# A change to a kernel

A Trainium2 kernel in raw Bass. Each change is traced through the code before it is run; then its result is given, and at the end why.

## The inputs

From the reference program:

~~~python
D_MODEL = 1024
BATCH = 1
SEQ = 1024
DEPTH = 2
N_A = max(1, DEPTH // 2)
N_B = DEPTH - N_A
D_RNN = 1280
RNN_BLOCKS = 10
RNN_BW = D_RNN // RNN_BLOCKS
CONV_WIDTH = 4
LRU_C = 8.0
N_HEADS = 8
QK_NOPE = 128
QK_ROPE = 64
V_DIM = 128
KV_RANK = 256
Q_RANK = 384
ROPE_THETA = 10000.0
Q_BLOCK = 128
ATTN_SCALE = (QK_NOPE + QK_ROPE) ** -0.5
EPS = 1e-6
DA_HEADS = 8
DA_HEAD_DIM = 64
DA_WIDTH = DA_HEADS * 2 * DA_HEAD_DIM
SSD_WIDTH = D_MODEL
SSD_HEAD_DIM = 64
SSD_HEADS = SSD_WIDTH // SSD_HEAD_DIM
SSD_GROUPS = 2
SSD_STATE = 128
SSD_CONV = 4
SSD_CHUNK = 128
SSD_CONV_DIM = SSD_WIDTH + 2 * SSD_GROUPS * SSD_STATE
SW_HEADS = 16
SW_KV_HEADS = 2
SW_GQ = SW_HEADS // SW_KV_HEADS
SW_HEAD_DIM = 64
SW_WIDTH = SW_HEADS * SW_HEAD_DIM
SW_KV_WIDTH = SW_KV_HEADS * SW_HEAD_DIM
WINDOW = 128
EPS_2 = 1e-5
N_EVEN = (DEPTH + 1) // 2
N_ODD = DEPTH // 2
EVEN_IN = 4 * DA_WIDTH + SSD_WIDTH + SSD_CONV_DIM + SSD_HEADS
ODD_IN = 2 * SW_WIDTH + 2 * SW_KV_WIDTH
def setup_inputs(seed=0):
    out = dict(first_inputs(seed))
    for name, value in second_inputs(seed + 1).items():
        if name != "x":
            out[name + "_2"] = value
    return out
def setup_inputs(seed=0):
    import zlib
    import numpy as np
    out = dict(_drawn_inputs(seed))
    spreads = {}
    factors = {'norm_a': 4.263,
     'b_rg': 8.0,
     'b_ig': 8.0,
     'norm_kv': 8.0,
     'kv_norm': 8.0,
     'norm_b': 8.0,
     'q_norm': 8.0,
     'norm_a_2': 2.871,
     'conv_b_a_2': 3.682,
     'ssd_norm_a_2': 4.879,
     'lambda_q1_a_2': 4.699,
     'lambda_k1_a_2': 8.0,
     'subln_a_2': 8.0,
     'norm_c_2': 8.0,
     'b_in_c_2': 5.678,
     'final_norm_2': 22.661,
     'd_skip_a_2': 7.371,
     'sinks_c_2': 36.39}
    for name, (base, spread) in spreads.items():
        noise = np.random.default_rng([zlib.crc32(name.encode()), seed]).standard_normal(out[name].shape)
        drawn = base * np.exp(spread * noise) if base else spread * noise
        out[name] = __import__('jax').numpy.asarray(drawn.astype(out[name].dtype))
    for name, factor in factors.items():
        out[name] = (out[name] * factor).astype(out[name].dtype)
    return out
~~~

## The kernel

This version passes the check below. Parts that the changes do not touch are left out, as marked.

~~~python
from contextlib import ExitStack
import numpy as np
import concourse.bass as bass
from concourse import mybir
from concourse.alu_op_type import AluOpType as ALU
F32 = mybir.dt.float32
F32R = mybir.dt.float32r
ACT = mybir.ActivationFunctionType
AX = mybir.AxisListType
P = 128
S = 1024
HALF = 512
# ... lines 13 to 15 left out
QG = 2 * P
RNN_TILES = 10
# ... lines 18 to 20 left out
DA_SCALE = 64.0 ** -0.5
# ... lines 22 to 24 left out
SW_PAIRS = 8
EPS1, EPS2 = 1e-6, 1e-5
BIG = 1e30
# ... lines 28 to 46 left out
class Core:
# ... lines 48 to 51 left out
    def sem(self, name):
        return self.ctx.enter_context(self.nc.semaphore(name))
    def sems(self, prefix, names):
        s = {n: self.nc.alloc_semaphore(name=f"{prefix}_{n}") for n in names.split()}
        self.stage_sems += s.values()
        return s
# ... lines 58 to 63 left out
        self.sp = self.pe = self.act = self.dve = self.pool = None
    def sync(self, program):
        self.sp = program
# ... lines 67 to 104 left out
def bank(ap, n):
    return ap[:, n * HALF:(n + 1) * HALF]
def as_f32(ap):
    return ap.bitcast(F32)
class Tile:
    def __init__(self, j0, h, per, i):
        self.slot = (j0 + h) % 2
        self.before = (j0 + h) // 2 + (per // 2) * i
        self.first = isinstance(self.before, int) and self.before == 0
def load_ahead(sp, k, j0, h, per, i, further=0, shift=None):
# ... lines 115 to 119 left out
def split_hi(act, k, t, width=DT * P):
    act.wait_ge(k.w_loaded[t.slot], t.before * 16 + 16)
    if not t.first:
        act.wait_ge(k.tile_done[t.slot], t.before)
    act.activation(k.w_hi_sb[:, t.slot, 0:width], k.w_raw[:, t.slot, 0:width],
                   ACT.Copy).then_inc(k.w_hi[t.slot], 1)
def split_lo(dve, k, t, width=DT * P):
    dve.wait_ge(k.w_hi[t.slot], t.before + 1)
    dve.tensor_tensor(k.w_lo_sb[:, t.slot, 0:width], k.w_raw[:, t.slot, 0:width],
                      as_f32(k.w_hi_sb[:, t.slot, 0:width]), ALU.subtract).then_inc(k.w_lo[t.slot], 1)
# ... lines 130 to 132 left out
    return pe.matmul(out, w_lo, x_hi, start=False, stop=last)
def wait_tile(pe, k, t):
    pe.wait_ge(k.w_lo[t.slot], t.before + 1)
    if not t.first:
        pe.wait_ge(k.acc_free[t.slot], t.before)
# ... lines 138 to 150 left out
def stats_pe_sum(pe, k, s, b, ss, inv, squares_sum=None):
    sq = k.stat_sq if squares_sum is None else squares_sum
# ... lines 153 to 166 left out
def stats_dve(dve, k, s, b, ss, eps):
    v, sd, r, u = (k.stat[:, n, :] for n in range(4))
# ... lines 169 to 180 left out
def begin(k, e, x_t, const, vec, factor, ahead):
# ... lines 182 to 185 left out
    sq = e.enter_context(nc.sbuf_tensor("begin_sq", [P, 2, S], F32))
# ... lines 187 to 269 left out
class Begun:
    def __init__(self, k, prefix, y0, raw, totals):
        self.k, self.y0, self.raw, self.totals = k, y0, raw, totals
        self.j0, self.split = k.tile, 0
        self.s = k.sems(prefix, " ".join(f"in{n}" for n in range(len(raw))) + " hi lo")
    def tile(self, q):
        return Tile(self.j0, q, 2, 0)
    def load(self, sp, d):
        n = len(self.raw)
        if d >= n:
            sp.wait_ge(self.s["lo"], d - n + 1)
        sp.dma_start(self.raw[d % n], self.k.y_dram[self.y0 + d][:, half(0)]).then_inc(self.s[f"in{d % n}"], 16)
    def high(self, act, d, y=None):
        k, n = self.k, len(self.raw)
        if y is None:
            act.wait_ge(self.s[f"in{d % n}"], 16 * (d // n) + 16)
            y = self.raw[d % n]
        act.activation(k.xh[:, d, half(0)], y, ACT.Copy).then_inc(self.s["hi"], 1)
    def low(self, dve, d, y=None):
        k, n = self.k, len(self.raw)
        if y is None:
            y = self.raw[d % n]
        dve.wait_ge(self.s["hi"], d + 1)
        dve.tensor_tensor(k.xl[:, d, half(0)], y, as_f32(k.xh[:, d, half(0)]), ALU.subtract).then_inc(self.s["lo"], 1)
# ... lines 294 to 305 left out
def project_halves(k, c, prefix, y0, kts, after, out=None, gain=None, begun=None, own=None):
# ... lines 307 to 319 left out
    def sb(name, shape, dt=F32):
        return c.enter_context(nc.sbuf_tensor(prefix + "_" + name, shape, dt))
# ... lines 322 to 330 left out
    sq = own["sq"] if "sq" in own else sb("sq", [P, 4, HALF])
# ... lines 332 to 336 left out
    if double:
        sum2 = own["sum2"] if "sum2" in own else sb("sum2", [P, S])
        sq2 = own["sq2"] if "sq2" in own else sb("sq2", [P, 4, HALF])
        gg, st = sb("gg", [P, DT]), sb("st", [P, 6, QT])
# ... lines 341 to 349 left out
        begun.load_rest = load_rest
# ... lines 351 to 357 left out
    done = RNN_TILES if ahead_ is not None else 0
    block = Stage()
    high = [k.xh[:, d, :] for d in range(DT)] + [x2h[:, d, :] for d in range(extra)]
    low = [k.xl[:, d, :] for d in range(DT)] + [x2l[:, d, :] for d in range(extra)]
# ... lines 362 to 365 left out
    def tile(q):
        return Tile(j0, q, 2, 0)
# ... lines 368 to 378 left out
        at = HALF + 16 * h + HS * n
# ... lines 380 to 410 left out
    def operand_high(act, q):
# ... lines 412 to 416 left out
        else:
            act.activation(high[d][:, half(h)], y, ACT.Identity,
                           scale=k.vec[:, VEC[gain] + d:VEC[gain] + d + 1]).then_inc(s["hi"], 1)
# ... lines 420 to 439 left out
        ahead_.high, ahead_.low = operand_high, operand_low
# ... lines 441 to 472 left out
    def _(pe):
        def part(q, kt):
            t = tile(q)
            if kt < DT:
                w = slice(kt * P, (kt + 1) * P)
                w_hi, w_lo = k.w_hi_sb[:, t.slot, w], k.w_lo_sb[:, t.slot, w]
            else:
                w = slice((kt - DT) * P, (kt - DT + 1) * P)
                w_hi, w_lo = w2h[:, q % 2, w], w2l[:, q % 2, w]
# ... lines 482 to 486 left out
                pe.wait_ge(s["one"], tiles)
# ... lines 488 to 521 left out
        def product(q, kt, n):
            t = tile(q)
            w = slice(kt * P, (kt + 1) * P)
            return three_passes(pe, bank(k.acc[:, t.slot, :], n), k.w_hi_sb[:, t.slot, w],
                                k.w_lo_sb[:, t.slot, w], bank(k.xh[:, kt, :], n), bank(k.xl[:, kt, :], n),
# ... lines 527 to 533 stand in the diff
                            pe.wait_ge(s["lo"], kt + 1)
                        mm = part(q, kt)
                    mm.then_inc(k.tile_done[tile(q).slot], 1)
            rest = kts - (2 if done else 4)
# ... lines 538 to 549 left out
        for q in range(2, tiles - end):
            if q < 4 and (begun is not None or done):
                pe.wait_ge(k.w_lo[tile(q).slot], tile(q).before + 1)
# ... lines 553 to 604 left out
    def _(act):
# ... lines 606 to 625 left out
        for q in range(tiles - end):
# ... lines 627 to 642 left out
            if double:
                if q >= ring:
                    act.wait_ge(s["sum2"], q - ring + 2)
                act.activation(sq2[:, q % ring, :], resid(q), ACT.Square,
                               scale=k.vec[:, VEC["final1"] + q % DT:VEC["final1"] + q % DT + 1]
# ... lines 648 to 698 left out
    def _(dve):
# ... lines 700 to 703 left out
        def statistics(h):
            at = slice(HS * h, HS * h + HS)
            dve.wait_ge(s["ss"], h + 1)
            if not double:
                v, sd, r, u = (k.stat[:, n, at] for n in range(4))
# ... lines 709 to 727 left out
        def scaled(h, d):
# ... lines 729 to 734 left out
                dve.tensor_tensor(to, x, factors(h), ALU.mult).then_inc(s["scaled"], 1)
# ... lines 736 to 778 left out
        def quarter_factor(c):
            v, sd, r, u = (k.stat[:, n, quarter_stats[c]] for n in range(4))
# ... lines 781 to 853 left out
class Ahead:
    count = 6
    def __init__(self, k, c):
        def sb(name, shape, dt=F32):
            return c.enter_context(k.nc.sbuf_tensor("out_a_" + name, shape, dt))
# ... lines 859 to 862 left out
def rglru(k, d, const, rows, ahead, factor):
# ... lines 864 to 869 left out
    def sb(name, cols=S, dt=F32):
        return d.enter_context(nc.sbuf_tensor("rnn_" + name, [P, cols], dt))
# ... lines 872 to 886 left out
    def g_tile(b):
        return Tile(j0, 1, 2, b)
# ... lines 889 to 959 left out
    def _(act):
        def front(b):
# ... lines 962 to 968 left out
            act.activation(conv_x(b), u[:, 3:S + 3], ACT.Identity, scale=col("conv_w", 30 + b),
                           bias=col("conv_b", b)).then_inc(s["conv"], 1)
        def reset_input(b):
            act.wait_ge(s["rg_done"], b + 1)
            act.activation(thr[:, :], gates[0], ACT.Tanh, scale=0.5, bias=col("b_rg", b)).then_inc(s["thr"], 1)
            if b:
# ... lines 975 to 980 stand in the diff
            g = g_tile(b)
            if b == last:
                act.wait_ge(s["g_front"], 1)
                for q in range(4):
                    ahead.high(act, q)
                split_hi(act, k, g_tile(b + 1))
            if b == last:
                reset_input(b)
                ahead.high(act, 4)
# ... lines 990 to 996 stand in the diff
                for q in range(5, ahead.count):
                    ahead.high(act, q)
            if b == 0:
                act.wait_ge(s["lam_sum"], 4)
                act.activation(k.small[:, 3:5], k.small[:, 0:2], ACT.Exp).then_inc(s["lam"], 1)
# ... lines 1002 to 1006 left out
            act.activation(a[:, :], thr[:, :], ACT.Exp, scale=k.decay[:, 0, b:b + 1],
# ... lines 1008 to 1021 left out
    def _(dve):
# ... lines 1023 to 1029 left out
                dve.tensor_scalar(k.vec[:, at], k.vec[:, at], 0.5, None, ALU.mult).then_inc(s["half"], 1)
# ... lines 1031 to 1063 left out
                                              in1=conv_x(b), op0=ALU.mult, op1=ALU.add))
        dve.memset(u[:, 0:3], 0.0).then_inc(s["edge"], 1)
# ... lines 1066 to 1071 stand in the diff
            dve.wait_ge(k.tile_done[g.slot], g.before + 1)
            if b:
                dve.wait_ge(s["y"], b)
            if b == last:
                split_lo(dve, k, g_tile(b + 1))
                for q in range(2):
                    ahead.low(dve, q)
            dve.tensor_tensor(sg[:, :], k.acc[:, g.slot, :], factor[:, :], ALU.mult
                              ).then_inc(k.acc_free[g.slot], 1)
            if b == last:
                for q in (2, 3):
                    ahead.low(dve, q)
            dve.wait_ge(s["tg"], b + 1)
# ... lines 1085 to 1091 stand in the diff
                lambda_sums()
            dve.wait_ge(s["thi"], b + 1)
            dve.scalar_tensor_tensor(out=bi[:, :], in0=thi[:, :], scalar=1.0, in1=conv_x(b),
                                     op0=ALU.add, op1=ALU.mult).then_inc(s["bi"], 1)
            if b == last:
                for q in range(4, ahead.count):
                    ahead.low(dve, q)
# ... lines 1099 to 1151 left out
def att_keys(t):
    return P * (t + 1)
# ... lines 1154 to 1173 left out
def mla_inputs(k, c, ka, kb, rope, tables):
# ... lines 1175 to 1181 left out
    def sb(name, shape):
        return c.enter_context(nc.sbuf_tensor("mlai_" + name, shape, F32))
    ckv, cq = sb("ckv", [P, KV_KT, S]), sb("cq", [P, Q_KT, S])
    sq, sum_q = sb("sq", [P, 2, S]), sb("sum_q", [P, S])
    t12 = c.enter_context(nc.sbuf_tensor("mlai_t12", [64, 2, S], F32))
# ... lines 1187 to 1191 left out
    def tile(h):
        return Tile(j0, h, 2, 0)
# ... lines 1194 to 1350 left out
    for n, done in ((0, k.positional), (1, k.w_loaded[t.slot])):
        sp.dma_start(k.w_raw[:, t.slot, 0:Q_KT * P].rearrange("p (t c) -> p t c", c=P)[:, :, HD * n:HD * n + HD],
                     k.stream[row + 4 * n].rearrange("p (t c) -> p t c", c=P)[:, 0:Q_KT, 0:HD]).then_inc(done, 16)
def mla_heads(k, c, ka, kb, rope, ready, kept):
# ... lines 1355 to 1360 left out
    s = k.sems("mlah", "ra rb qah qal qh kh vtr vals gate stored s_full top shifted exp rec p pt pth pv y")
    def sb(name, shape, dt=F32):
        return c.enter_context(nc.sbuf_tensor("mlah_" + name, shape, dt))
# ... lines 1364 to 1371 left out
    pth = [sb("pth0", [P, QT - 2, QG]), sb("pth1", [P, QT, QG])]
    probs = (k.stat_sq, k.stat_diag)
# ... lines 1374 to 1380 stand in the diff
    last = MLA_HEADS - 1
    def start(b):
# ... lines 1383 to 1385 left out
    def tile(name, b):
        return Tile(j0, index(name, b), 2, 0)
# ... lines 1388 to 1394 left out
    def _(sp):
        def load(n):
            t = Tile(j0, n, 2, 0)
            if n < len(tiles) and tiles[n][0] == "r":
                load_positional(sp, k, t, row0 + 4 * tiles[n][1] + MLA_ROWS["r"])
                return
            row = 4 * tiles[n][1] + MLA_ROWS[tiles[n][0]] if n < len(tiles) else 4 * MLA_HEADS + n - len(tiles)
            sp.wait_ge(k.w_lo[t.slot], t.before)
            sp.dma_start(k.w_raw[:, t.slot, :], k.stream[row0 + row]).then_inc(k.w_loaded[t.slot], 16)
# ... lines 1404 to 1433 left out
    def _(pe):
# ... lines 1435 to 1460 left out
        def scores(b, t, between=None):
# ... lines 1462 to 1468 left out
            nk, par = att_keys(t), b % 2
# ... lines 1470 to 1515 left out
        for b in range(MLA_HEADS):
            more = b < last
# ... lines 1518 to 1559 left out
    def _(act):
        def exp(b, t):
            nk = att_keys(t)
# ... lines 1563 to 1565 left out
        def split(name, b):
# ... lines 1567 to 1585 left out
        def values(b):
            for j in range(2):
                act.wait_ge(s["vtr"], 2 * b + j + 1)
                act.activation(bank(v, j), slots[j], ACT.Copy).then_inc(s["vals"], 1)
        split("r", 0)
        act.wait_ge(k.tile_done[tile("v", 0).slot], tile("v", 0).before + 1)
        split("q", 0)
        evacuate("v", 0)
        evacuate("r", 0)
        split("k", 0)
        evacuate("q", 0)
        rotated(0)
        split("v", 1)
        evacuate("k", 0)
        split("q", 1)
        for sem, value in kept:
            act.wait_ge(sem, value)
        exp(0, 0)
# ... lines 1604 to 1629 stand in the diff
                    odd = b % 2
                    if t == 1 and odd:
                        split("q", b + 1)
                    if t == 2:
                        if odd:
                            evacuate("r", b + 1)
                        split("k", b + 1)
# ... lines 1637 to 1648 left out
    def _(dve):
        def maximum(b, t):
            N = QT * b + t
            st = k.att[:, :, t % 2, 0:1]
# ... lines 1653 to 1655 left out
            dve.tensor_scalar(st[:, 1, :], st[:, 0, :], -MLA_SCALE, None, ALU.mult).then_inc(s["shifted"], 1)
        def norm(b, t):
            N = QT * b + t
            st = k.att[:, :, t % 2, 0:1]
# ... lines 1660 to 1673 left out
        def split(name, b):
# ... lines 1675 to 1680 left out
        def rotate(b, part):
            t, at = tile("r", b - b % 2), 64 * (b % 2)
            turned, raw = t12[:, 0, :], t12[:, 1, :]
# ... lines 1684 to 1711 left out
        for b in range(MLA_HEADS):
            more = b < last
            for t in range(QT):
# ... lines 1715 to 1729 left out
                if more:
                    if t == 1 and odd:
                        split("q", b + 1)
                    if t == 2:
                        split("k", b + 1)
                    if (3 <= t <= 5 and odd) or (1 <= t <= 4 and not odd):
                        rotate(b + 1, t - 1 - odd)
                    if t == 6:
# ... lines 1738 to 1750 stand in the diff
                    if t == 2 and odd:
                        rotate(b + 1, 0)
                    if t == 4 + odd:
                        split("v", b + 2)
                    if t == 6:
# ... lines 1756 to 1762 stand in the diff
           "tmp": pth[1][:, :, :].rearrange("p (n a) q -> p n (a q)", n=4),
           "sum2": pth[0][:, 0:4, :].rearrange("p a q -> p (a q)"),
           "free": ((s["pv"], 4 * MLA_HEADS), (begun.s["lo"], DT))}
# ... lines 1766 to 1770 left out
def differential_attention(k, d, tables):
    nc = k.nc
# ... lines 1773 to 1786 stand in the diff
    proj = k.acc[:, 0, :]
    slots, out_v = (bank(k.acc[:, 1, :], 0), bank(k.acc[:, 1, :], 1)), k.acc[:, 1, HALF:HALF + QG]
# ... lines 1789 to 1797 left out
    def g_tile(b):
        return Tile(j0, 3, per, b)
# ... lines 1800 to 1802 left out
    def _(sp):
        sp.dma_start(o[64:128, 0, :], tables[1][64:128, :]).then_inc(s["tab_q"], 16)
        sp.dma_start(g[64:128, :], tables[2][64:128, :]).then_inc(s["tab_k"], 16)
        load_ahead(sp, k, j0, 2, per, 0, shift=shift)
# ... lines 1807 to 1818 left out
    def _(pe):
# ... lines 1820 to 1830 left out
                mm.then_inc(s["half"] if n == 0 else k.tile_done[t.slot], 1)
# ... lines 1832 to 1842 left out
        def scores(b, t):
            nk = att_keys(t)
            if t == 0:
                pe.wait_ge(k.acc_free[q_tile(b).slot], q_tile(b).before + 1)
                if not b:
                    pe.wait_ge(s["kbr"], 2)
                pe.wait_ge(s["qbr"], b + 1)
                pe.wait_ge(s["freed"], place("k", b))
            if t == 4:
                pe.wait_ge(k.acc_free[k_tile(b).slot], k_tile(b).before + 1)
                if b:
                    pe.wait_ge(s["y_out"], 2 * b)
            for m in range(2):
                if t:
                    pe.wait_ge(s["exp"], 2 * (QT * b + t - 1) + m + 1)
                elif b:
                    pe.wait_ge(s["exp"], 2 * QT * b)
                for at in range(0, nk, HALF):
# ... lines 1861 to 1869 stand in the diff
            pe.wait_ge(s["p"], QT * b + t + 1)
            if t == 0:
                pe.wait_ge(s["vals"], 2 * b + 2)
            else:
                pe.wait_ge(s["pth"], PIECES * b + piece_at(t - 1) + 1)
            for n, at, w in pieces(t):
                if at:
                    pe.wait_ge(s["pth"], PIECES * b + piece_at(t))
# ... lines 1878 to 1881 left out
                mm.then_inc(s["pt"], 1)
        def values(b, g_):
            pe.wait_ge(s["pth"], PIECES * b + (piece_at(2 * g_ + 2) if g_ < 3 else PIECES))
# ... lines 1885 to 1943 left out
                if n and kt == 3:
                    turn_output(last)
# ... lines 1946 to 1951 stand in the diff
    @block.scalar
    def _(act):
        def value_half(b, n):
# ... lines 1955 to 1959 left out
            act.activation(bank(vt, n), bank(proj, n), ACT.Copy).then_inc(s["freed"] if n == 0 else k.acc_free[t.slot], 1)
# ... lines 1961 to 1980 left out
        def values(b):
            if b:
                act.wait_ge(s["pv"], 4 * b)
            for j in range(2):
                act.wait_ge(s["vtr"], 2 * b + j + 1)
                act.activation(bank(v, j), slots[j], ACT.Copy).then_inc(s["vals"], 1)
        def gate(b, n):
            t = g_tile(b)
            if n == 0:
                act.wait_ge(s["half"], place("g", b))
                if b:
                    act.wait_ge(s["y_out"], 2 * b)
                else:
                    act.wait_ge(s["kbr"], 2)
            else:
                act.wait_ge(k.tile_done[t.slot], t.before + 1)
            act.activation(bank(g, n), bank(proj, n), ACT.Tanh, scale=0.5).then_inc(s["tanh"], 1)
        def exp(b, t):
            nk = att_keys(t)
            for m in range(2):
# ... lines 2001 to 2007 stand in the diff
            act.wait_ge(s["pv"], 4 * b + g_ + 1)
# ... lines 2009 to 2011 left out
        def squares(b, g_):
            act.wait_ge(s["y"], 4 * b + g_ + 1)
            for t in (2 * g_, 2 * g_ + 1):
                if b or t:
                    act.wait_ge(s["sq"], QT * b + t)
                act.activation(squared[:, :], o[:, b % 2, t * P:(t + 1) * P], ACT.Square,
                               accum_out=ssq[:, t:t + 1]).then_inc(s["sq"], 1)
        def root(b):
            act.wait_ge(s["v"], b + 1)
            act.activation(k.stat[:, 1, :], k.stat[:, 0, :], ACT.Sqrt).then_inc(s["sd"], 1)
# ... lines 2022 to 2069 left out
    def _(dve):
        def queries(b, n, src):
            t = q_tile(b)
            for m in range(2):
# ... lines 2074 to 2078 left out
                elif m == 1 and b:
                    ins.then_inc(s["freed"], 1)
        def keys(b, n):
            t = k_tile(b)
            for m in range(2):
                dve.wait_ge(s["kac"], 4 * b + 2 * n + m + 1)
                kk = first_keys[64 * m:64 * m + 64, :] if not b and not n else bank(proj[64 * m:64 * m + 64, :], n)
                ins = dve.tensor_tensor(bank(kb[0:64, m, :], n), kk,
                                        as_f32(bank(ka[0:64, m, :], n)), ALU.subtract)
                if m == 1:
                    ins.then_inc(s["freed"] if n == 0 else k.acc_free[t.slot], 1)
        def gate(b, n):
            t = g_tile(b)
            dve.wait_ge(s["tanh"], 2 * b + n + 1)
            dve.scalar_tensor_tensor(out=bank(g, n), in0=bank(g, n), scalar=1.0, in1=bank(proj, n), op0=ALU.add,
                                     op1=ALU.mult).then_inc(s["freed"] if n == 0 else k.acc_free[t.slot], 1)
        def maximum(b, t):
# ... lines 2096 to 2105 stand in the diff
            link = Link(dve, s["rec"], 4 * QT, b)
            link.n = 4 * t
            dve.wait_ge(s["exp"], 2 * (QT * b + t) + 1)
            link(dve.reciprocal(st[:, 3, 0:1], st[:, 2, 0:1]))
            link(dve.tensor_scalar(probs[0][:, 0:nk], probs[0][:, 0:nk], st[:, 3, 0:1], None, ALU.mult))
            dve.wait_ge(s["exp"], 2 * (QT * b + t) + 2)
            link(dve.reciprocal(st[:, 3, 1:2], st[:, 2, 1:2]))
            link(dve.tensor_tensor(st[:, 3, 1:2], st[:, 3, 1:2], k.neg_lam[:, :], ALU.mult))
            if t:
                dve.wait_ge(s["pt"], PIECES * b + piece_at(t))
            elif b:
                dve.wait_ge(s["pt"], PIECES * b)
            dve.scalar_tensor_tensor(out=both[:, 0:nk], in0=probs[1][:, 0:nk], scalar=st[:, 3, 1:2],
                                     in1=probs[0][:, 0:nk], op0=ALU.mult, op1=ALU.add).then_inc(s["p"], 1)
        def statistics(b):
            v_, sd, r, u = (k.stat[:, n, :] for n in range(4))
            dve.wait_ge(s["sq"], QT * b + QT)
            dve.tensor_scalar(v_, ssq[:, :], 1.0 / P, EPS2, ALU.mult, ALU.add).then_inc(s["v"], 1)
            dve.wait_ge(s["sd"], b + 1)
            newton(Link(dve, s["chain"], 5, b), dve, v_, sd, r, u)
            mine = o[:, b % 2, :].rearrange("p (t c) -> p t c", c=P)
            dve.scalar_tensor_tensor(out=mine, in0=mine, scalar=0.5 * (1 - LAMBDA_INIT),
                                     in1=r.unsqueeze(2).to_broadcast([P, QT, P]), op0=ALU.mult, op1=ALU.mult
                                     ).then_inc(s["scaled"], 1)
        def finish(b):
            dve.wait_ge(s["turned"], b + 1)
            for n in range(2):
# ... lines 2133 to 2138 stand in the diff
        queries(0, 0, k.acc[:, 1, :])
        dve.tensor_scalar(qb[64:128, 1, :], o[64:128, 0, :], first, None, ALU.mult).then_inc(s["qbr"], 1)
        queries(0, 1, k.acc[:, 1, :])
        keys(0, 0)
        split_lo(dve, k, g_tile(0))
# ... lines 2144 to 2168 left out
                dve.tensor_scalar(rows_, as_f32(rows_), 0.5, None, ALU.mult).then_inc(s["qbr"], 1)
# ... lines 2170 to 2193 left out
class Chunks:
    def __init__(self, k, c):
# ... lines 2196 to 2200 left out
        def sb(name, shape):
            return c.enter_context(nc.sbuf_tensor("ssd_" + name, shape, F32))
# ... lines 2203 to 2206 left out
        self.btok, self.cbm, self.st = sb("btok", [P, QG]), sb("cbm", [P, 2, P]), sb("st", [P, 2, 5, 2])
# ... lines 2208 to 2281 left out
        act.activation(ef, ef, ACT.Relu, scale=-1.0).then_inc(self.s["e2"], 1)
        act.wait_ge(self.s["e2"], b + 1)
        act.activation(ef, ef, ACT.Exp, scale=-1.0).then_inc(self.s["e"], 1)
def conv_tiles(k, m):
# ... lines 2286 to 2300 left out
        def tile(i, h):
            if not isinstance(i, int):
                load_ahead(sp, k, j0, h, 2, i, shift=m.shift)
            sp.wait_ge(s["y"], 2 * i + h + 1)
            sp.dma_start(k.g_dram[bass.ds(2 * i + h, 1)].rearrange("a p c -> (a p) c"), y[:, :]
                         ).then_inc(s["stored"], 16)
# ... lines 2307 to 2316 left out
    def _(act):
        def tile(i, h):
            t, b = Tile(j0, h, 2, i), 2 * i + h
            act.wait_ge(k.tile_done[t.slot], t.before + 1)
            if not isinstance(i, int) or h:
                act.wait_ge(s["y"], b)
            act.activation(u[:, 3:S + 3], k.acc[:, t.slot, :], ACT.Copy)
            act.activation(xc[:, :], k.acc[:, t.slot, :], ACT.Identity,
                           scale=k.vec[:, bass.ds(VEC["conv_w2"] + 36 + b, 1)],
                           bias=k.vec[:, bass.ds(VEC["conv_b2"] + b, 1)]).then_inc(k.acc_free[t.slot], 1)
            if not isinstance(i, int) or h:
                split_hi(act, k, Tile(j0, h + 2, 2, i))
            act.wait_ge(s["taps"], 3 * b + 3)
            act.activation(tg[:, :], xc[:, :], ACT.Tanh).then_inc(s["tanh"], 1)
# ... lines 2331 to 2336 left out
        def tile(i, h):
            t, b = Tile(j0, h, 2, i), 2 * i + h
            dve.wait_ge(k.acc_free[t.slot], t.before + 1)
            link = Link(dve, s["taps"], 3, b)
            for tap in (2, 1, 0):
                link(dve.scalar_tensor_tensor(out=xc[:, :], in0=u[:, tap:tap + S],
                                              scalar=k.vec[:, bass.ds(VEC["conv_w2"] + 12 * tap + b, 1)],
                                              in1=xc[:, :], op0=ALU.mult, op1=ALU.add))
            if not isinstance(i, int) or h:
                split_lo(dve, k, Tile(j0, h + 2, 2, i))
            dve.wait_ge(s["tanh"], b + 1)
            if not isinstance(i, int) or h:
                dve.wait_ge(s["stored"], 16 * b)
            dve.scalar_tensor_tensor(out=y[:, :], in0=tg[:, :], scalar=1.0, in1=xc[:, :],
                                     op0=ALU.add, op1=ALU.mult).then_inc(s["y"], 1)
# ... lines 2352 to 2355 left out
def step_sizes_and_z(k, m):
# ... lines 2357 to 2366 left out
    x, neg, mag, e, u, v, p, da, cs, cst = (wk[:, n, :] for n in range(10))
# ... lines 2368 to 2382 left out
        def tile(i, h):
            t = z_tile(i, h)
            load_ahead(sp, k, j0, 1 + h, 2, i, shift=m.shift)
            sp.wait_ge(k.acc_free[t.slot], t.before + 1)
            sp.dma_start(k.z_dram[bass.ds(2 * i + h, 1)].rearrange("a p c -> (a p) c"), z[:, h, :]
                         ).then_inc(s[f"stored{h}"], 16)
# ... lines 2389 to 2395 left out
        load_ahead(sp, k, j0, 0, 2, 0, shift=m.shift)
# ... lines 2397 to 2403 left out
        def tile(i, h):
            t = z_tile(i, h)
            wait_tile(pe, k, t)
            for kt in range(DT):
                mm = multiply_part(pe, k, t, k.acc[:, t.slot, :], kt, DT)
                if 2 * i + h == Z_TILES - 1:
                    if kt < DT - 1:
                        mm.then_inc(s["read"], 1)
                    if kt == 4:
                        pe.wait_ge(k.acc_free[z6.slot], z6.before + 1)
                        m.turn_x(pe, 0)
            mm.then_inc(k.tile_done[t.slot], 1)
# ... lines 2416 to 2435 left out
        def tile(i, h):
            t = z_tile(i, h)
            split_hi(act, k, Tile(j0, 2 + h, 2, i))
            if 2 * i + h == Z_TILES - 1:
                for d in range(DT - 1):
                    act.wait_ge(s["read"], d + 1)
                    m.operand_high(act, d)
                    if d == 4:
                        m.x_by_token(act, 0)
            act.wait_ge(k.tile_done[t.slot], t.before + 1)
            if 2 * i + h == Z_TILES - 1:
                m.operand_high(act, DT - 1)
            act.wait_ge(s[f"stored{h}"], 16 * i)
            act.activation(z[:, h, :], k.acc[:, t.slot, :], ACT.Copy).then_inc(k.acc_free[t.slot], 1)
# ... lines 2450 to 2460 left out
        def tile(i, h):
            split_lo(dve, k, Tile(j0, 2 + h, 2, i))
            if 2 * i + h == Z_TILES - 1:
                for d in range(DT):
                    m.operand_low(dve, d)
# ... lines 2466 to 2498 left out
def ssd_chunks(k, m):
    j0 = k.tile
    k.tile += DT
    s, tab, xbc, e, zc, dg, btok, cbm, st = m.s, m.tab, m.xbc, m.e, m.zc, m.dg, m.btok, m.cbm, m.st
# ... lines 2503 to 2513 left out
        at = slice(0, SSD_HEADS) if g is None else slice(g * SSD_HEADS // 2, (g + 1) * SSD_HEADS // 2)
        col = tab[:, b, n, at]
        return col.unsqueeze(2).to_broadcast([P, SSD_HEADS if g is None else SSD_HEADS // 2, HD])
    def tile(j):
        return Tile(j0, j, 2, 0)
# ... lines 2519 to 2527 left out
        load_ahead(sp, k, j0, 0, 2, 0, shift=m.shift)
# ... lines 2529 to 2642 left out
    def _(act):
# ... lines 2644 to 2652 left out
        def squares(b):
            act.wait_ge(s["yy"], b + 1)
            for g in range(2):
                act.activation(tz[:, g * HALF:(g + 1) * HALF], yy[:, b % 2, g * HALF:(g + 1) * HALF], ACT.Square,
                               accum_out=st[:, b % 2, 0, g:g + 1]).then_inc(s["sq"], 1)
# ... lines 2658 to 2707 left out
    def _(dve):
# ... lines 2709 to 2726 left out
        def norm(b):
            v, sd, r, u = (st[:, b % 2, n, :] for n in range(1, 5))
# ... lines 2729 to 2791 left out
def window_attention(k, c, d, const):
# ... lines 2793 to 2796 left out
    s = k.sems("sw", "table sinks kah kac kal kbc vtr vhi vals qah qal slope graw tanh gate s_full top "
                     "sinkd exp sum rec p pt pth ptl pv y stored")
    def sb(name, shape, dt=F32R):
        return c.enter_context(nc.sbuf_tensor("sw_" + name, shape, dt))
    v_hi, v_lo = sb("v_hi", [P, S]), sb("v_lo", [P, S])
    bias = sb("bias", [P, 2, 2, 3 * P], F32)
    dist, less_sink = sb("dist", [P, 3 * P], F32), sb("less_sink", [P, 2 * SW_PAIRS], F32)
    pth, ptl = sb("pth", [P, 2, 2 * QG]), sb("ptl", [P, 2, 2 * QG])
    probs = sb("probs", [P, 2, 2, QG], F32)
    g = sb("g", [P, S], F32)
    st = sb("st", [P, 2, 8, 2], F32)
    y, tg, vt = k.stat_sq, k.stat_diag, g
    raw = sb("raw", [P, 4, HALF], F32)
    ka, kb, qa = (d.enter_context(nc.sbuf_tensor("sw_" + name, shape, F32R)) for name, shape in
                  (("ka", [P, 2, S]), ("kb", [P, 2, S]), ("qa", [P, 2, 2, S])))
# ... lines 2812 to 2818 stand in the diff
    first_q = k.aux[:, 1, :]
    def q_tile(i, par):
        return Tile(j0, 2 + 2 * par, per, i)
    def g_tile(i, par):
        return Tile(j0, 3 + 2 * par, per, i)
    def rows(e):
        return slice(64 * e, 64 * e + 64)
    def pairs(eng, pair):
        for p in range(SW_PAIRS):
            pair(p // 2, p % 2, p == SW_PAIRS - 1)
    @block.sync
    def _(sp):
# ... lines 2831 to 2834 left out
        def pair(i, par, last):
            if not last:
# ... lines 2837 to 2844 stand in the diff
            sp.wait_ge(s["y"], 2 * QT * (p + 1))
            dst = k.y_dram[p] if isinstance(p, int) else k.y_dram[bass.ds(p, 1)].rearrange("a p c -> (a p) c")
            sp.dma_start(dst, y[:, :]).then_inc(s["stored"], 16)
        pairs(sp, pair)
        sp.wait_ge(s["stored"], 16 * SW_PAIRS)
    def pe_scores(pe, p, par, n, t_q):
        N = QT * p + n
        if not (isinstance(N, int) and N < 2):
            pe.wait_ge(s["top"], 2 * (N - 1))
# ... lines 2854 to 2861 left out
        mm.then_inc(s["s_full"], 1)
# ... lines 2863 to 2933 left out
    def act_slopes(act, p, par):
        for e in range(2):
            act.activation(bias[:, par, e, :], dist[:, :], ACT.Copy,
                           scale=k.row[:, bass.ds(ROW["slopes8"] + 2 * p + e, 1)]).then_inc(s["slope"], 1)
# ... lines 2938 to 2944 left out
    def _(act):
# ... lines 2946 to 2958 left out
        act.wait_ge(s["vtr"], 1)
# ... lines 2960 to 2963 left out
        def pair(i, par, last):
            p = 2 * i + par
            for n in range(QT):
                N = QT * p + n
                act.wait_ge(s["pt"], N + 1)
                act.activation(pth[:, n % 2, :], turned, ACT.Copy).then_inc(s["pth"], 1)
                if n + 1 < QT or not last:
                    act_exp(act, p if n + 1 < QT else p + 1, (n + 1) % QT)
                if n == 0:
                    act.wait_ge(s["y"], 2 * N)
                    act_gate(act, g_tile(i, par), p)
                if last:
# ... lines 2976 to 2991 stand in the diff
                    act_queries(act, q_tile(i, par + 1), p + 1, 1 - par, k.acc[:, q_tile(i, par + 1).slot, :])
        pairs(act, pair)
    def dve_queries(dve, t, p, par, e, src):
        dve.wait_ge(s["qah"], 2 * p + e + 1)
        ins = dve.scalar_tensor_tensor(out=qa[64:128, par, e, :], in0=src[rows(e), :],
                                       scalar=k.vec[rows(e), bass.ds(VEC["b_q"] + p, 1)],
                                       in1=as_f32(qa[0:64, par, e, :]), op0=ALU.add, op1=ALU.subtract)
        ins.then_inc(s["qal"] if e == 0 else k.acc_free[t.slot], 1)
    def dve_max(dve, p, n):
        N = QT * p + n
        t = st[:, n % 2, :, :]
        dve.wait_ge(s["s_full"], N + 1)
        if n == 0:
            dve.wait_ge(s["slope"], 2 * p + 2)
        if N >= 2:
            dve.wait_ge(s["pt"], N - 1)
# ... lines 3008 to 3028 left out
    def _(dve):
# ... lines 3030 to 3042 left out
        dve.tensor_tensor(v_lo[:, :], k.aux[:, 0, :], as_f32(v_hi[:, :]), ALU.subtract).then_inc(s["vals"], 1)
# ... lines 3044 to 3049 left out
        def pair(i, par, last):
            p = 2 * i + par
            for n in range(QT):
                N = QT * p + n
                more = n + 1 < QT or not last
# ... lines 3055 to 3057 left out
                dve.wait_ge(s["pth"], N + 1)
                dve.tensor_tensor(ptl[:, n % 2, :], turned, as_f32(pth[:, n % 2, :]), ALU.subtract
                                  ).then_inc(s["ptl"], 1)
                if n in (2, 7) and not last:
                    split_lo(dve, k, g_tile(i, par + 1) if n == 2 else q_tile(i, par + 2))
# ... lines 3063 to 3065 left out
                if more:
                    dve_norm(dve, *after)
                if n == 0:
                    dve.wait_ge(s["tanh"], p + 1)
                    dve.scalar_tensor_tensor(out=g[:, :], in0=tg[:, :], scalar=1.0, in1=g[:, :],
                                             op0=ALU.add, op1=ALU.mult).then_inc(s["gate"], 1)
                    dve.wait_ge(s["gate"], p + 1)
                    dve.wait_ge(s["stored"], 16 * p)
# ... lines 3074 to 3085 stand in the diff
                    dve.scalar_tensor_tensor(out=y[rows(e), at], in0=out_v[rows(e), e * P:(e + 1) * P], scalar=0.5,
                                             in1=g[rows(e), at], op0=ALU.mult, op1=ALU.mult
                                             ).then_inc(s["y"], 1)
        pairs(dve, pair)
    return block, begun, ((s["stored"], 16 * SW_PAIRS), (begun.s["lo"], SW_PAIRS))
def build(nc, stream, x_t, const, tables, vec, rows, out, y_dram, g_dram, z_dram, cs_dram, stop=99):
    with ExitStack() as ctx:
        k = Core(nc, ctx)
        k.stream, k.y_dram, k.g_dram, k.z_dram, k.cs_dram = stream, y_dram, g_dram, z_dram, cs_dram
        def sb(name, shape, dt=F32):
            return ctx.enter_context(nc.sbuf_tensor(name, shape, dt))
# ... lines 3097 to 3101 left out
        k.w_lo_sb = sb("w_lo", [P, 2, DT * P], F32R)
# ... lines 3103 to 3105 left out
        k.ident_r = sb("ident_r", [P, P], F32R)
        k.ones = sb("ones", [P, P])
        k.triu = sb("triu", [P, P])
        k.mask_r = sb("mask_r", [P, 2 * QG], F32R)
# ... lines 3110 to 3119 left out
        k.aux = ctx.enter_context(nc.psum_tensor("aux", [P, 2, S], F32))
# ... lines 3121 to 3129 left out
            elif name == "tile_done":
# ... lines 3131 to 3173 left out
    one, two = ft(w_out_a[0][:1024]), ft(w_out_a[0][1024:])
# ... lines 3175 to 3257 left out
~~~

## The check

Each version is built for the chip and then run in the instruction-level simulator with its race detector on. The run must end, and the outputs must be finite and agree with the reference within bounds. A version can fail by a data race, a semaphore race, a deadlock, NaN or inf, wrong values, a read of memory that it has not written, or a refusal by the build. The simulator fills memory that was never written with NaN and refuses most reads of bytes that still belong to an earlier tile. The race detector takes semaphore waits and drains, with what follows from them, as order. Queue order serves between TensorE's matmuls and transposes, except in the row-tile case below; on another engine it does not order a compute instruction's write after an earlier compute instruction's read, whatever the distance. It also counts as data races, when nothing orders them, two engines on one PSUM bank and 32-partition quadrant, reads included; two matmuls from different row tiles of one tiling mode into one bank and quadrant; and two Pool instructions in which different Q7 cores both read or both write the same 16 partitions, the cores being counted from each operand's start partition. A wait on an engine's compute instruction covers its earlier compute instructions. Most reads of SBUF or PSUM bytes last written under another tensor's name are refused, padding included.

## Change 1, to the kernel above

~~~diff
--- before.py
+++ after.py
@@ -527,7 +527,10 @@
                                 kt == 0, kt == DT - 1)
         if begun is None:
             for q in range(2):
-                wait_tile(pe, k, tile(q))
+                if q and done:
+                    pe.wait_ge(k.w_lo[tile(q).slot], tile(q).before + 1)
+                else:
+                    wait_tile(pe, k, tile(q))
                 if sequential:
                     for kt in range(kts):
                         if not q:
@@ -975,6 +978,7 @@
                 act.wait_ge(s["scan"], b)
             act.activation(thi[:, :], gates[1], ACT.Tanh, scale=0.5, bias=col("b_ig", b)).then_inc(s["thi"], 1)
         front(0)
+        split_hi(act, k, g_tile(1))
         act.wait_ge(s["mag"], 1)
         act.activation(dw[:, 3, :], dw[:, 2, :], ACT.Exp, scale=-1.0).then_inc(s["e"], 1)
         for b in range(RNN_TILES):
@@ -990,7 +994,8 @@
             act.wait_ge(k.acc_free[g.slot], g.before + 1)
             act.activation(tg[:, :], sg[:, :], ACT.Tanh, scale=0.5).then_inc(s["tg"], 1)
             if b < last:
-                split_hi(act, k, g_tile(b + 1))
+                if b:
+                    split_hi(act, k, g_tile(b + 1))
                 front(b + 1)
                 split_hi(act, k, x_tile(b + 2))
             else:
@@ -1066,6 +1071,7 @@
         dve.wait_ge(s["edge"], 1)
         dve.wait_ge(ahead.factor_ready, 1)
         front(0)
+        split_lo(dve, k, g_tile(1))
         constants()
         for b in range(RNN_TILES):
             g = g_tile(b)
@@ -1085,7 +1091,8 @@
             dve.scalar_tensor_tensor(out=sg[:, :], in0=tg[:, :], scalar=1.0, in1=sg[:, :],
                                      op0=ALU.add, op1=ALU.mult).then_inc(s["sg"], 1)
             if b < last:
-                split_lo(dve, k, g_tile(b + 1))
+                if b:
+                    split_lo(dve, k, g_tile(b + 1))
                 front(b + 1)
                 split_lo(dve, k, x_tile(b + 2))
             if b == 0:
@@ -1374,7 +1381,7 @@
     begun = Begun(k, "mla_out", 0, [bank(rope, n) for n in range(2)] + [bank(vt, n) for n in range(2)],
                   (bank(k.acc[:, 0, :], 0), bank(k.acc[:, 0, :], 1)))
     block = Stage()
-    begun.split = 1
+    begun.split = 2
     slots, out_v = (bank(k.acc[:, 1, :], 0), bank(k.acc[:, 1, :], 1)), k.acc[:, 1, HALF:HALF + QG]
     first = {"v": k.aux[:, 0, :], "r": k.aux[:, 1, :], "q": k.acc[:, 0, :], "k": k.acc[:, 1, :]}
     shapes = {"v": (KV_KT, Q_KT), "k": (KV_KT, Q_KT), "q": (Q_KT, 0), "r": (Q_KT, 0)}
@@ -1604,26 +1611,26 @@
         for b in range(MLA_HEADS):
             more = b < last
             for t in range(QT):
+                if not more and t == 6:
+                    begun.high(act, 6)
+                    act.wait_ge(s["y"], 4 * b + 2)
+                    begun.high(act, 7, bank(y, 0))
                 if 0 < t < 7:
                     exp(b, t + 1)
                 if t == 1:
                     values(b)
                     if more:
                         evacuate("v", b + 1)
-                if not more:
-                    if t < 7:
-                        begun.high(act, t)
-                    if t == 6:
-                        act.wait_ge(s["y"], 4 * b + 2)
-                        begun.high(act, 7, bank(y, 0))
+                if not more and t < 6:
+                    begun.high(act, t)
                 for n, at, w in pieces(t):
                     act.wait_ge(s["pt"], PIECES * b + n + 1)
                     act.activation(pth[t // 2 % 2][:, at:at + w, (t % 2) * P:(t % 2 + 1) * P],
                                    slots[at // 4][:, 0:w * P].rearrange("p (n q) -> p n q", q=P),
                                    ACT.Copy).then_inc(s["pth"], 1)
                 if not more and t == 7:
-                    act.wait_ge(k.tile_done[begun.tile(0).slot], begun.tile(0).before + 1)
-                    split_hi(act, k, begun.tile(2))
+                    for q in (2, 3):
+                        split_hi(act, k, begun.tile(q))
                 if t == 0:
                     exp(b, 1)
                 if more:
@@ -1738,13 +1745,14 @@
                         rope_low(b + 1)
                         lower("k", b + 1)
                         output(b, 2)
-                if not more:
-                    if t < 7:
-                        begun.low(dve, t)
-                    if t == 6:
-                        begun.low(dve, 7, bank(y, 0))
+                if not more and t < 6:
+                    begun.low(dve, t)
+                    if t == 5:
+                        begun.low(dve, 6)
                 if t + 2 < QT:
                     maximum(b, t + 2)
+                if not more and t == 5:
+                    begun.low(dve, 7, bank(y, 0))
                 if more:
                     if t == 3 + odd:
                         lower("q", b + 1)
@@ -1756,7 +1764,8 @@
                         split("q" if odd else "r", b + 2)
                     if t == 7:
                         maximum(b + 1, 0)
-        split_lo(dve, k, begun.tile(2))
+        for q in (2, 3):
+            split_lo(dve, k, begun.tile(q))
         output(last, 3)
     own = {"raw": begun.raw, "ring": 2, "sq": v[:, :].rearrange("p (n c) -> p n c", c=HALF),
            "sq2": g[:, :].rearrange("p (n c) -> p n c", c=HALF), "squares": ((s["stored"], 16 * MLA_HEADS),),
@@ -1773,14 +1782,15 @@
     per = 4
     j0, shift = k.tile, k.shift
     k.tile += per * DA_HEADS
-    s = k.sems("da", "tab_k tab_q kbr qbr qbh kac kbl half freed vtr vals tanh y_out stored sq v sd chain scaled turned "
-                     "s_full top shifted exp rec p pt pth pv y")
+    s = k.sems("da", "strip tab_k tab_q kbr qbr qbh kac kbl half freed vtr vals tanh y_out stored sq v sd chain scaled turned "
+                     "s_full shifted exp rec p pt pth pv y")
     def sb(name, shape, dt=F32):
         return d.enter_context(nc.sbuf_tensor("da_" + name, shape, dt))
     o = sb("o", [P, 2, S])
     qa, qb, ka, kb = (sb(n, [P, 2, S], F32R) for n in ("qa", "qb", "ka", "kb"))
     vt, v, both, g = (sb(n, [P, S]) for n in ("vt", "v", "both", "g"))
     squared, ssq = sb("squared", [P, P]), sb("ssq", [P, QT])
+    strip = sb("strip", [P, S])
     pth = sb("pth", [P, QT, QG])
     probs = (k.stat_sq, k.stat_diag)
     block = Stage()
@@ -1861,9 +1871,6 @@
                     w = min(HALF, nk - at)
                     out = k.aux[:, m, at:at + w]
                     pe.matmul(out, qa[:, m, t * P:(t + 1) * P], ka[:, m, at:at + w], start=True, stop=False)
-                    if at + w == nk:
-                        pe.matmul(k.aux[:, m, nk - P:nk], k.ident_r[:, :], k.mask_r[:, 0:P],
-                                  start=False, stop=False)
                     mm = pe.matmul(out, qb[:, m, t * P:(t + 1) * P], kb[:, m, at:at + w], start=False, stop=True)
                 mm.then_inc(s["s_full"], 1)
         def turn(b, t):
@@ -1946,6 +1953,9 @@
         mm.then_inc(k.tile_done[second.slot], 1)
     @block.gpsimd
     def _(pool):
+        pool.memset(strip[:, 0:S - P], 0.0).then_inc(s["strip"], 1)
+        pool.tensor_copy(strip[:, S - P:S], as_f32(k.mask_r[:, 0:P])).then_inc(s["strip"], 1)
+        pool.wait_ge(s["strip"], 2)
         pool.wait_ge(s["tab_k"], 16)
         for m in range(2):
             pool.tensor_copy(kb[64:128, m, :], g[64:128, :]).then_inc(s["kbr"], 1)
@@ -2001,7 +2011,7 @@
                 act.wait_ge(s["shifted"], 2 * (QT * b + t) + m + 1)
                 if b or t:
                     act.wait_ge(s["p"], QT * b + t)
-                act.activation(probs[m][:, 0:nk], k.aux[:, m, 0:nk], ACT.Exp, scale=DA_SCALE,
+                act.activation(probs[m][:, 0:nk], k.aux[:, m, 0:nk], ACT.Exp, scale=-1.0,
                                bias=k.att[:, 1, t % 2, m:m + 1],
                                accum_out=k.att[:, 2, t % 2, m:m + 1]).then_inc(s["exp"], 1)
         def output(b, g_):
@@ -2096,10 +2106,11 @@
             for m in range(2):
                 st = k.att[:, :, t % 2, m:m + 1]
                 done = 2 * (QT * b + t) + m
+                scores = k.aux[:, m, 0:att_keys(t)]
                 dve.wait_ge(s["s_full"], done + 1)
-                dve.reduce_max(st[:, 0, :], k.aux[:, m, 0:att_keys(t)], AX.X).then_inc(s["top"], 1)
-                dve.wait_ge(s["top"], done + 1)
-                dve.tensor_scalar(st[:, 1, :], st[:, 0, :], -DA_SCALE, None, ALU.mult).then_inc(s["shifted"], 1)
+                dve.tensor_tensor_reduce(out=scores, in0=scores, in1=strip[:, S - att_keys(t):S], scale=-DA_SCALE,
+                                         scalar=BIG, op0=ALU.add, op1=ALU.min, accum_out=st[:, 1, :]
+                                         ).then_inc(s["shifted"], 1)
         def softmax(b, t):
             nk = att_keys(t)
             st = k.att[:, :, t % 2, :]
@@ -2133,6 +2144,7 @@
                 dve.scalar_tensor_tensor(out=bank(o[:, b % 2, :], n), in0=o_turned[n],
                                          scalar=k.vec[:, VEC["subln"]:VEC["subln"] + 1], in1=bank(g, n),
                                          op0=ALU.mult, op1=ALU.mult).then_inc(s["y_out"], 1)
+        dve.wait_ge(s["strip"], 2)
         dve.wait_ge(s["tab_q"], 16)
         first = k.vec[64:128, VEC["slope8"]:VEC["slope8"] + 1]
         dve.tensor_scalar(qb[64:128, 0, :], o[64:128, 0, :], first, None, ALU.mult)
@@ -2812,7 +2824,7 @@
     acc = k.acc[:, j0 % 2, :]
     begun = Begun(k, "sw_out", 0, [raw[:, n, :] for n in range(4)], (bank(acc, 0), bank(acc, 1)))
     ready = 2 * (QT * (SW_PAIRS - 1) + QT // 2)
-    begun.split = 1
+    begun.split = 2
     block = Stage()
     scores = [k.aux[:, 0, n * HALF:(n + 1) * HALF] for n in range(2)]
     turned, out_v = k.aux[:, 1, 0:HALF], k.aux[:, 1, HALF:HALF + QG]
@@ -2837,8 +2849,12 @@
                 for h in (4 + 2 * par, 5 + 2 * par):
                     load_ahead(sp, k, j0, h, per, i, shift=shift)
             p = 2 * i + par
+            if p == SW_PAIRS - 2:
+                for d in range(4):
+                    sp.wait_ge(s["stored"], 16 * d + 16)
+                    begun.load(sp, d)
             if last:
-                for d in range(SW_PAIRS - 1):
+                for d in range(4, SW_PAIRS - 1):
                     sp.wait_ge(s["stored"], 16 * d + 16)
                     begun.load(sp, d)
                 begun.load_rest(sp)
@@ -2976,16 +2992,19 @@
                     if n == 0:
                         act.wait_ge(k.tile_done[g_tile(i, par).slot], g_tile(i, par).before + 1)
                         split_hi(act, k, begun.tile(1))
-                    if n < SW_PAIRS - 1:
-                        begun.high(act, n)
-                    if n == 6:
+                    if n in (1, 2, 3):
+                        begun.high(act, n + 3)
+                    if n == 7:
+                        for q in (2, 3):
+                            split_hi(act, k, begun.tile(q))
+                    if n == 5:
                         act.wait_ge(s["y"], ready)
                         begun.high(act, SW_PAIRS - 1, y[:, 0:HALF])
-                    if n == 7:
-                        act.wait_ge(k.tile_done[begun.tile(0).slot], begun.tile(0).before + 1)
-                        split_hi(act, k, begun.tile(2))
                 if n in (1, 5) and not last:
                     split_hi(act, k, g_tile(i, par + 1) if n == 1 else q_tile(i, par + 2))
+                if p == SW_PAIRS - 2 and n in (6, 7):
+                    for d in (2 * n - 12, 2 * n - 11):
+                        begun.high(act, d)
                 if n == 2 and not last:
                     act_slopes(act, p + 1, 1 - par)
                 if n == 4 and not last:
@@ -3074,12 +3093,16 @@
                 if last:
                     if n == 0:
                         split_lo(dve, k, begun.tile(1))
-                    if n < SW_PAIRS - 1:
-                        begun.low(dve, n)
-                    if n == 6:
+                    if n in (1, 2, 3):
+                        begun.low(dve, n + 3)
+                    if n == 5:
                         begun.low(dve, SW_PAIRS - 1, y[:, 0:HALF])
                     if n == 7:
-                        split_lo(dve, k, begun.tile(2))
+                        for q in (2, 3):
+                            split_lo(dve, k, begun.tile(q))
+                if p == SW_PAIRS - 2 and n in (6, 7):
+                    for d in (2 * n - 12, 2 * n - 11):
+                        begun.low(dve, d)
                 dve.wait_ge(s["pv"], N + 1)
                 at = slice(n * P, (n + 1) * P)
                 for e in range(2):
~~~

### Trace

1. Hunks in order.
 - `project_halves` PE: for `q` = 1 with `done`, waits `w_lo` only and drops the `acc_free` wait.
 - `rglru` ACT/DVE: the split of `g_tile(1)` moves from trip 0 to just after `front(0)`.
 - `mla_heads`: `begun.split` 1 to 2; highs 6 and 7 move before `exp(b, 7)`, lows 6 and 7 move to t = 5; tiles 2 and 3 are both split at the end.
 - `differential_attention`: semaphore `top` out, `strip` in; new SBUF `strip` [P, S]; the mask matmul goes; `reduce_max` plus `tensor_scalar` become one `tensor_tensor_reduce` in place on `k.aux`; Exp scale becomes -1.0.
 - `window_attention`: `begun.split` 2; loads 0..3 and highs/lows 0..3 move into pair 6; 4..6 go to n = 1..3, 7 to n = 5; tiles 2 and 3 are split at n = 7.

2. Dropped `acc_free` wait. Out tile 1 shares its slot with g tile 9. Its accumulator is freed by the DVE multiply into `sg` at b = 9. Can PE write that slot first? In the sequential form, q = 0 runs all kts and waits `pe.wait_ge(s["lo"], kt + 1)`. Lows 0 and 1 stand before that multiply, but lows 2 and 3 follow it. Waiting for `lo` = 3 therefore covers the multiply. The non-sequential order is left out.

3. `rglru` split. `g_tile(1)` has `before` one above `g_tile(0)`, so ACT waits for tile_done of g 0, after `front(0)` and before `s["mag"]`. Does g 0 need anything ACT issues later? On ACT, `conv_x(0)` is already out; on DVE, `split_lo(g_tile(1))` stands after `front(0)` and before `constants()`. Neither `mag` nor `e` is a visible operand of the g product. Trips 1..8 split g 2..9, trip 9 splits g 10, so each tile is split once and both engines agree. The PE order is left out.

4. MLA highs and lows. ACT emits 0..5 at t = 0..5, then 6 and 7 at the start of t = 6: `hi` still counts in order. DVE at t = 5 has `low(6)` waiting hi = 7, `maximum(b, 7)`, then `low(7)` waiting hi = 8. Can this cycle? ACT reaches t = 6 after the pth copies of t = 5, which need p of t = 5; that norm belongs to lines left out ahead of the lows. ACT then waits `s["y"]` at 4b + 2, the output of group 1. `output(b, 2)` is printed at t = 6 for earlier heads, placing group 1 earlier, likely before these lows. ACT's `exp(b, 7)` needs `maximum(b, 7)`, which DVE issues before `low(7)` and which needs only `high(6)` before it. No cycle in the printed lines.

5. MLA tiles 2 and 3. The removed explicit wait on tile 0 was `before + 1`; `split_hi` of tile 2 waits `k.tile_done[t.slot], t.before`, the same number, so nothing is lost. Tile 3 waits in the same way for tile 1. DVE then splits and goes on to `output(last, 3)`. Would tile 1's product need that output? It covers half 0, whose operand comes from the first bank of `y`, ready at 4b + 2. The raw load of tile 3 in this stage and the PE trip of tile 1 are left out. `load(n)` is written for any n past the heads' tiles, and tile 3's load needs only `w_lo` of tile 1.

6. DA arithmetic. Is the softmax the same? The old form gave exp(c·s − c·max). The new one stores −c·(s + mask) in `k.aux`, and the min from `BIG` gives −c·max in `st[:, 1]`. Exp with scale −1 gives exp(c·(s + mask) − c·max). The strip slice `S - att_keys(t):S` for t = 0 is the last 128 columns, the mask itself. For t = 3 it is 384 zeros then the mask; for t = 7 the whole strip. This matches the old mask at `nk - P:nk`.

7. DA accumulation and order. Each bank still begins with `start=True` and ends with `stop=True`; the removed matmul had neither flag. The DVE rewrite follows `s_full`; ACT's Exp follows `shifted`; PE's next write at m waits `exp`. So the new PSUM write is bracketed by the same semaphores as the old read. m = 0 and m = 1 occupy different banks, so ACT on one and DVE on the other do not collide. The Trainium skill's page on PSUM allows 4-byte VectorE writes and one tensor input from PSUM; here the second input is SBUF. `st[:, 0]` loses its writer, and its printed reader went too.

8. Strip. Pool writes columns 0..895 and 896..1023, both under `da_strip`, in SBUF. DVE waits `strip` = 2 before anything printed, so every byte is written before the first read. `mask_r` is read by Pool without a local wait; the stage's SP program also begins with DMAs into `o` and `g` without waits, which points to an order at the stage's start. Growth is 4 KiB per partition; the total cannot be formed. The semaphore count is unchanged.

9. Window loads. In pair 6, SP loads d = 0..3 after `stored` 16..64, already reached by pairs 0..3. `raw` is its own tensor, and d < 4 needs no `lo`. Then d = 4..6 wait `lo` = 1..3, supplied by pair 6 at n = 6, 7. Pair 6's store, needed for d = 6, precedes in SP's list and is waited for.

10. Window `xh` overwrite. Highs 0..3 now write `k.xh[:, 0..3, half(0)]` before ACT's wait on tile_done of g tile 7. Does PE still read those columns for that tile? ACT at n = 6 has passed `act.wait_ge(s["pt"], N + 1)`, which covers PE work issued before that turn. The interleaving is left out. q of pair 7 is evacuated around n = 4, and the g weights are split at n = 1, which fits g kts two per trip over n = 4..7: kts 0..3 then precede the n = 6 turn. DVE's lows inherit the order through `hi`. This is the riskiest move, but no printed line contradicts it.

11. Window tail. High 7 at n = 5 waits y = 2·(56 + 4) = 120, DVE's n = 3 trip, which is earlier than DVE's own low 7. At n = 7 DVE splits tiles 2 and 3 before its last `pv` wait. Tile 1 needs half 0 only, so it does not hang on the last y.

12. Weighing. No certain fault appears. The riskiest new access is the early `xh` overwrite in pair 6, closed as far as printed by the `pt` wait; next are the 4 KiB growth and tile 3's unseen load. The forecast is that the version passes.

Verdict before the run: it passes the check (chance of passing: 66 in 100).

### Result

The version passed the check.

## Why change 1 passed

A near version failed with a data race:

~~~text
RaceCondition: Serialization hazard (Pool instruction with Q7 core 4 reading SBUF partitions 64-79 then Pool instruction with Q7 core 0 reading SBUF partitions 64-79): the earlier instruction is Pool instruction #58 and engine Pool is only synchronized with Pool instructions through #56 when the current instruction issues; two Q7 cores both reading, or both writing, the same 16 SBUF partitions at the same time can corrupt data and hang the Pool engine (seen on trn2 hardware). Make the Pool engine wait for the earlier instruction's completion before it issues the current one.
Earlier instruction:
[cut]
~~~

From that version to this one:

~~~diff
--- before.py
+++ after.py
@@ -528,5 +528,8 @@
         if begun is None:
             for q in range(2):
-                wait_tile(pe, k, tile(q))
+                if q and done:
+                    pe.wait_ge(k.w_lo[tile(q).slot], tile(q).before + 1)
+                else:
+                    wait_tile(pe, k, tile(q))
                 if sequential:
                     for kt in range(kts):
@@ -976,4 +979,5 @@
             act.activation(thi[:, :], gates[1], ACT.Tanh, scale=0.5, bias=col("b_ig", b)).then_inc(s["thi"], 1)
         front(0)
+        split_hi(act, k, g_tile(1))
         act.wait_ge(s["mag"], 1)
         act.activation(dw[:, 3, :], dw[:, 2, :], ACT.Exp, scale=-1.0).then_inc(s["e"], 1)
@@ -991,5 +995,6 @@
             act.activation(tg[:, :], sg[:, :], ACT.Tanh, scale=0.5).then_inc(s["tg"], 1)
             if b < last:
-                split_hi(act, k, g_tile(b + 1))
+                if b:
+                    split_hi(act, k, g_tile(b + 1))
                 front(b + 1)
                 split_hi(act, k, x_tile(b + 2))
@@ -1067,4 +1072,5 @@
         dve.wait_ge(ahead.factor_ready, 1)
         front(0)
+        split_lo(dve, k, g_tile(1))
         constants()
         for b in range(RNN_TILES):
@@ -1086,5 +1092,6 @@
                                      op0=ALU.add, op1=ALU.mult).then_inc(s["sg"], 1)
             if b < last:
-                split_lo(dve, k, g_tile(b + 1))
+                if b:
+                    split_lo(dve, k, g_tile(b + 1))
                 front(b + 1)
                 split_lo(dve, k, x_tile(b + 2))
@@ -1949,4 +1956,5 @@
         pool.memset(strip[:, 0:S - P], 0.0).then_inc(s["strip"], 1)
         pool.tensor_copy(strip[:, S - P:S], as_f32(k.mask_r[:, 0:P])).then_inc(s["strip"], 1)
+        pool.wait_ge(s["strip"], 2)
         pool.wait_ge(s["tab_k"], 16)
         for m in range(2):
~~~

It could most easily have broken on the Pool queue in `differential_attention`. `pool.tensor_copy(strip[:, S - P:S], as_f32(k.mask_r[:, 0:P]))` starts at partition 0 and reads 128 partitions. The next Pool compute, `pool.tensor_copy(kb[64:128, m, :], g[64:128, :])`, starts at partition 64. Cores are counted from the operand's start partition, a settled rule for Pool compute instructions, so core 4 of the first copy and core 0 of the second both read partitions 64-79.

The checker counts two cores reading the same 16 partitions, with no wait between, as a race. The Trainium skill's GPSIMD page likewise says consecutive Pool instructions are no barrier between the cores.

`pool.wait_ge(s["strip"], 2)` closes it: the value 2 needs the increments of both the memset and the strip copy, so that copy has completed before the `g` copies issue. The wait on `tab_k` counts only a DMA. The near version lacks this line, and its message names exactly core 4 then core 0 on partitions 64-79; that Pool #58 is the strip copy is likely, since the shown part names no operands. The other differing hunks add no Pool instruction.

On a chip. No chip run of this version is shown, and a pass in the simulator leaves that open.

The trace in hindsight. The forecast was right, but the trace missed the risk that the near version failed on. Step 8 treated the strip only as DVE's input ("DVE waits `strip` = 2 before anything printed") and never set the added Pool copy beside its neighbour, the copy of `g[64:128, :]`, nor mentioned Pool's own wait. Step 12's "riskiest new access is the early `xh` overwrite" was therefore misplaced: the strip copy followed by the `g` copy was the access that the near version's message points to as failing without its wait. Recounted, the strip slices, `ready` = 120 and the split counts hold. Steps 2, 3, 4, 5 and 10 rested partly on left-out lines, and step 8 on a guess about `mask_r`; the pass settles these doubts for the simulator only.

To carry over. When a Pool instruction is added beside another whose operands start at a different partition, count the Q7 cores from each start partition and look for a Pool wait on the first one's completion if two cores read, or both write, the same 16 partitions.
